# A change to a kernel

A Trainium2 kernel in raw Bass. Each change is traced through the code before it is run; then its result is given, and at the end why.

## The inputs

From the reference program:

~~~python
D_MODEL = 1024
BATCH = 1
SEQ = 512
DEPTH = 2
GRID_W = 64
CTX_LEN = 256
EPS = 1e-6
POOL_WINDOWS = (2, 4, 8, 16)
POOL_GROUPS = len(POOL_WINDOWS)
POOL_GROUP_DIM = D_MODEL // 8
POOL_WIDTH = POOL_GROUPS * POOL_GROUP_DIM
SGU_HEADS = 4
SGU_HEAD_DIM = D_MODEL // 8
SGU_WIDTH = SGU_HEADS * SGU_HEAD_DIM
CHUNK = 128
AB_IN = 2 * POOL_WIDTH + 3 * SGU_WIDTH
AB_MIX = POOL_WIDTH + SGU_WIDTH
FNET_HEADS = 4
FNET_HEAD_DIM = D_MODEL // 8
FNET_WIDTH = FNET_HEADS * FNET_HEAD_DIM
MLA_HEADS = 8
QK_NOPE = 64
QK_ROPE = 32
V_DIM = 64
Q_LORA = D_MODEL // 4
KV_LORA = D_MODEL // 8
MLA_WIDTH = MLA_HEADS * V_DIM
CD_IN = 2 * FNET_WIDTH + Q_LORA + KV_LORA + QK_ROPE + MLA_WIDTH
CD_MIX = FNET_WIDTH + MLA_WIDTH
ROPE_AXIS = QK_ROPE // 2
ROPE_BASE = 10000.0
Q_BLOCK = 128
ALPHA = (2 * DEPTH) ** 0.25
BETA = (8 * DEPTH) ** -0.25
N_EVEN = (DEPTH + 1) // 2
N_ODD = DEPTH // 2
CHUNK_2 = 64
HEAD_DIM = 64
N_HEADS_TOTAL = D_MODEL // HEAD_DIM
N_HEADS_B = N_HEADS_TOTAL // 4
def setup_inputs(seed=0):
    out = dict(first_inputs(seed))
    for name, value in second_inputs(seed + 1).items():
        if name != "x":
            out[name + "_2"] = value
    return out
def setup_inputs(seed=0):
    import zlib
    import numpy as np
    out = dict(_drawn_inputs(seed))
    spreads = {}
    factors = {'ctx': 8.0,
     'c_ctx': 5.279,
     'ab_b_mod': 8.0,
     'ab_pool_scale': 8.0,
     'ab_sgu_b': 8.0,
     'cd_b_mod': 8.0,
     'cd_q_norm': 8.0,
     'cd_kv_norm': 8.0,
     'cd_w_q_up': 6.632,
     'diff_lambda_k1_2': 8.0,
     'rel_bias_2': 2.681}
    for name, (base, spread) in spreads.items():
        noise = np.random.default_rng([zlib.crc32(name.encode()), seed]).standard_normal(out[name].shape)
        drawn = base * np.exp(spread * noise) if base else spread * noise
        out[name] = __import__('jax').numpy.asarray(drawn.astype(out[name].dtype))
    for name, factor in factors.items():
        out[name] = (out[name] * factor).astype(out[name].dtype)
    return out
~~~

## The kernel

This version passes the check below. Parts that the changes do not touch are left out, as marked.

~~~python
from contextlib import ExitStack
import math
import numpy as np
import concourse.bass as bass
from concourse import mybir
F32 = mybir.dt.float32
F32R = mybir.dt.float32r
ACT = mybir.ActivationFunctionType
ALU = mybir.AluOpType
AX = mybir.AxisListType
P = 128
D = 1024
KT = D // P
L = 512
# ... lines 15 to 18 left out
BANK = 512
# ... lines 20 to 46 left out
CD_PIECES = {n: divmod(i, 4) for i, n in enumerate((4, 6, 7, 8, 10, 12, 14, 15, 21, 22, 23, 24, 26, 27, 28, 30))}
LATE_MOD = [("ab_w_mod", c0) for c0 in range(2 * D, 3 * D, CW)] + [("cd_w_mod", c0) for c0 in range(0, 3 * D, CW)]
TAIL = 4
STARTS = {0: 0, 1: 512, 3: 896, 2: 1024}
# ... lines 51 to 56 left out
AB_STEPS.append(("end", 7))
MOD_BEHIND = {(1, 0, 0): (16,), (1, 0, 1): (17,), (1, 1, 0): (18, 19), (2, 0, 0): (20,), (2, 1, 0): (21,), (3, 0, 0): (22,), (3, 1, 0): (23,)}
for _i, _ch in enumerate((1, 2, 3, 4, 5, 8, 9)):
    if _ch < 9:
        AB_STEPS.append(("split", (2, 3, 4, 5, 8, 9)[_i]))
    for _j in range(2):
        for _r in range(2):
            AB_STEPS.append(("group", _ch, _j, _r))
            AB_STEPS += [("mod", n) for n in MOD_BEHIND.get((_ch, _j, _r), ())]
            if _ch in (4, 5) and _r == 0:
                AB_STEPS.append(("gate", _ch - 4, _j))
    AB_STEPS.append(("end", _ch))
AB_MID = [(kind, g, r) for kind in ("pool", "sgu") for r in range(2) for g in range(4)]
AB_TAIL = [("norm", "ab_x", 0), ("norm", "ab_x", 1), ("turn", "ab_x", 0), ("norm", "ab_x", 2), ("turn", "ab_x", 1), ("norm", "ab_x", 3),
           ("turn", "ab_x", 2), ("turn", "ab_x", 3), ("norm", "ab_c", 0), ("norm", "ab_c", 1)]
class Signal:
    def __init__(self, sem, step=1):
        self.sem, self.step, self.count, self.values = sem, step, 0, {}
    def mark(self, event):
        self.count += self.step
        self.values[event] = self.count
        return self.sem, self.step
    def __getitem__(self, event):
        return self.sem, self.values.get(event, 1)
    def top(self):
        return self.sem, max(1, self.count, *self.values.values(), 1)
class Tally:
    def __getattr__(self, name):
        return self
    def __call__(self, *args, **kwargs):
        return self
class Ring:
    def __init__(self, slots):
        self.slots, self.at = list(slots), 0
    def take(self):
        self.at += 1
        return self.slots[(self.at - 1) % len(self.slots)]
    def take_pair(self):
        if self.at % 2:
            self.take()
        b = self.take()
        self.take()
        return b
def weight_plan():
    plan, number = [], {}
    def add(key, *what):
        number[key] = len(plan)
        plan.append(what)
    for ch in (6, 0, 7, 1, 2, 3, 4, 5, 8, 9):
        add(("ab_in", ch), "ab_w_in", 0, "cols", ch * CW, CW, True)
    for c in range(4):
        add(("ab_out", c), "ab_w_out", 0, "rows", 256 * c, 2, True)
    for ch, (c0, n) in enumerate(CD_CHUNKS):
        add(("cd_in", ch), "cd_w_in", 0, "cols", c0, n, True)
    for c in range(2):
        add(("fnet", c), "cd_fnet_w", 0, "fnet", 256 * c, 256, True)
    for c in range(4):
        add(("cd", c), "cd_w_out", 0, "rows", 256 * c, 2, True)
    for layer in range(DEPTH):
        for f in (1, 2):
            if f == 2:
                for c, (_, pieces) in enumerate(MIX_CHUNKS):
                    add(("mix_in", layer, c), "w_in_2", layer, "pieces", pieces, CW, True)
                for c in range(4):
                    add((("mix", layer), c), "w_out_2", layer, "rows", 256 * c, 2, True)
            for c in range(FF // CW):
                add(("gate", f, layer, c), f"ffn{f}_w_gate_2", layer, "cols", c * CW, CW, True)
                add(("up", f, layer, c), f"ffn{f}_w_up_2", layer, "cols", c * CW, CW, True)
            for c in (*range(FT // 2 - 3), FT // 2 - 2, FT // 2 - 1, FT // 2 - 3):
                add((("ffn", f, layer), c), f"ffn{f}_w_down_2", layer, "rows", 256 * c, 2, True)
    return plan, number
def mix_streams():
    bands = [(h, t) for p in (0, 1) for t in range(NT) for h in (2 * p, 2 * p + 1)] + [(h, t) for t in range(NT) for h in (4, 5)]
    diffs = [(h, t) for p in (0, 1) for t in range(NT) for h in (2 * p, 2 * p + 1)]
    streams = {}
    for letter, name, items in (("a", "band_scores", bands), ("b", "band_turn", bands), ("c", "band_values", bands), ("d", "diff_scores", diffs),
                                ("e", "diff_weights", diffs), ("f", "diff_turn", diffs), ("g", "diff_values", diffs)):
        streams[letter] = [(name, i, *item) for i, item in enumerate(items)]
# ... lines 135 to 141 stand in the diff
    for c in range(2, len(MIX_CHUNKS)):
        dense.append(("chunk", c))
        if MIX_CHUNKS[c][0][0] == "V":
            dense += [("project_v", c, t, piece) for t in range(NT) for piece in range(2)]
            streams["k"] += [("keep_v", c, t) for t in range(NT)]
        else:
            dense += [("project", c, part, piece) for part in range(2) for piece in range(4)]
            streams["k"] += [("keep", c, part) for part in range(2)]
    streams["p"] = dense + [("projected",)] + [("out", t, c, h) for t in range(NT) for c in range(TAIL) for h in range(2)]
    streams["w"] = [("split", c + 1) for c in range(2, len(MIX_CHUNKS))] + [("split_out", 1), ("split_out", 2), ("split_out", 3), ("split_next",)]
    streams["x"] = [("stick_split", i) for i in range(3)]
    for letter, name, n in (("m", "assemble_norm", NT), ("l", "assemble_gain", NT), ("y", "out_end", NT), ("q", "square", NT - 1), ("r", "turn", NT - 1)):
        streams[letter] = [(name, t) for t in range(n)]
    streams["n"], streams["o"] = ([("assemble_turn", t, part) for t in range(NT)] for part in range(2))
    streams["v"] = [("widen",)]
    return streams
MIX_ENGINES = {"chunk": "pe", "project": "pe", "project_v": "pe", "keep": "act", "keep_v": "act", "projected": "pe", "out": "pe", "out_end": "act dve pool", "widen": "pe",
# ... lines 159 to 171 stand in the diff
            "xmxxlcccowwncmaalomymlnlcqcooynqrywqryr"),
    "pool": "stststmmymmqyqyqy",}
def mix_order(engine):
    at = {letter: iter([step for step in steps if engine in MIX_ENGINES[step[0]].split()]) for letter, steps in mix_streams().items()}
    order = [next(at[letter]) for letter in MIX_LETTERS[engine]]
    assert all(next(rest, None) is None for rest in at.values())
    return order
PLAN, CHUNK = weight_plan()
MIX_ORDER = {engine: mix_order(engine) for engine in MIX_LETTERS}
LATE_BAND = 20
BAND_ITEM = {(step[2], step[3]): step[1] for step in MIX_ORDER["dve"] if step[0] == "band_scores"}
DIFF_ITEM = {(step[2], step[3]): step[1] for step in MIX_ORDER["pe"] if step[0] == "diff_scores"}
def build(nc, A, out):
    ctx = ExitStack()
    names = [0]
    def sb(scope, name, shape, dt=F32):
        names[0] += 1
        return scope.enter_context(nc.sbuf_tensor(f"{name}_{names[0]}", shape, dt))
    with ctx:
        signals = []
        def signal(name, step=1):
            signals.append(Signal(ctx.enter_context(nc.semaphore(name)), step))
            return signals[-1]
        vecs_landed, ident_landed = signal("vectors_landed", 16), signal("ident_landed", 16)
        x_landed, ctx_landed = [signal(f"x_landed_{i}", 16) for i in range(NT)], signal("ctx_landed", 16)
        raw_landed = [signal(f"raw_landed_{i}", 16) for i in range(2)]
        mod_landed = [signal(f"mod_w_landed_{i}", 16) for i in range(8)]
        late_landed = [signal(f"late_mod_landed_{i}", 16) for i in range(3)]
        pool_w_landed, sgu_w_landed, sgu_b_landed = (signal(f"{n}_landed", 16) for n in ("pool_w", "sgu_w", "sgu_b"))
        pre_g_landed = signal("pre_g_landed", 16)
        count_landed, post_g_landed = signal("inv_count_landed", 16), signal("post_g_landed", 16)
        g_row_landed, b_row_landed = signal("g_row_landed", 16), signal("b_row_landed", 16)
        dft_d_landed, dft_l_landed, mla_landed = (signal(f"{n}_landed", 16) for n in ("dft_d", "dft_l", "mla"))
        band_landed, stick_landed = signal("band_bias_landed", 16), signal("stick_consts_landed", 16)
        lam_landed, dist_landed = signal("lambda_consts_landed", 16), signal("distances_landed", 16)
        stored = signal("stored", 16)
        psum_full = signal("psum_full")
        w_hi_made, silu_c_made, mod_row_made = signal("w_hi_made"), signal("silu_c_made"), signal("mod_row_made")
        scaled_act, h_hi_made, ab_kept = signal("scaled_by_act"), signal("h_hi_made"), signal("ab_kept")
        gb_silu, gate_row_made, normed = signal("gb_silu_made"), signal("gate_row_made"), signal("normed")
        cd_kept, squared, f_cs_made = signal("cd_kept"), signal("squared"), signal("f_cs_made")
        f_first_kept = signal("f_first_kept")
        v_made, k_made, q_made, keys_shared = (signal(n) for n in ("v_made", "k_made", "q_made", "keys_shared"))
        exp_made, probs_turned = signal("exp_made"), signal("probs_turned_by_act")
        silu_made, ff_hi_made, mix_kept = signal("silu_made"), signal("ff_hi_made"), signal("mix_kept")
        lam_exp, stick_copied, stick_step = signal("lambda_exp_made"), signal("stick_copied"), signal("stick_step_act")
        attn_kept = signal("attention_kept_by_act")
        ln_put = signal("ln_put")
        swap_zeroed, slots_zeroed, q_turned = signal("rope_swap_zeroed"), signal("zero_rows_made"), signal("q_rope_put")
        mod_sum_made, silu_zeroed = signal("mod_sum_made"), signal("silu_zeroed")
        cols_made, mod_made, w_lo_made = signal("cols_made"), signal("mod_made"), signal("w_lo_made")
        scale_made, part_made, h_lo_made = signal("one_plus_scale_made"), signal("scaled_by_dve"), signal("h_lo_made")
        sgu_w_turned, diag_made, v_stats = signal("sgu_w_turned"), signal("gate_diag_made"), signal("v_stats_made")
        v_normed, u_gated_made, mixed = signal("v_normed"), signal("u_gated_made"), signal("mixed")
        biased, residual, kept_dve = signal("variance_biased"), signal("residual_step"), signal("latent_kept_by_dve")
        rope_step, maxed, turned_dve = signal("rope_step"), signal("row_max_made"), signal("probs_turned_by_dve")
        summed, gated, ff_lo_made = signal("reciprocal_made"), signal("up_gated"), signal("ff_lo_made")
        stick_dve = signal("stick_step_dve")
        attn_put, lam_made, weighed = signal("attention_put"), signal("lambda_made"), signal("maps_weighed")
        biased_in, ob_step = signal("scores_biased"), signal("subln_step")
        pool_biased = signal("mean_biased_by_pool")
        consts_set, zeroed, pooled = signal("consts_set"), signal("pool_in_zeroed"), signal("pooled")
        rsqrt_made, ln_made, masked, stick_cut = (signal(n) for n in ("rsqrt_made", "ln_made", "band_masked", "stick_masked"))
        bank_of, freed = {}, {}
        psum = ctx.enter_context(nc.psum_tensor("psum", [P, 8 * BANK], F32))
        def bank(b, n=BANK, off=0):
            return psum[:, b * BANK + off:b * BANK + off + n]
        def full(event, n=BANK, off=0):
            return bank(bank_of.get(event, 0), n, off)
        def rows(event, p0, p1, n=BANK, off=0):
            b = bank_of.get(event, 0)
            return psum[p0:p1, b * BANK + off:b * BANK + off + n]
        raw = [sb(ctx, "raw", [P, 2048]) for _ in range(2)]
        w_split = [(sb(ctx, "w_hi", [P, 2048], F32R), sb(ctx, "w_lo", [P, 2048], F32R)) for _ in range(2)]
        X = sb(ctx, "X", [P, NT, D])
        probs_scope = ExitStack()
        sb(probs_scope, "first_blocks", [P, 4, L])
        probs = [sb(probs_scope, "probs", [P, LA]) for _ in range(2)]
# ... lines 250 to 345 left out
        q_c, k_c = (sb(mix, n, [P, 3, L]) for n in ("q_c", "k_c"))
# ... lines 347 to 369 left out
        for i in range(3):
            feature[i * P] = (q_a[:, i, :], 0.125)
            feature[384 + i * P] = (k_a[:, i, :], 1.0)
            feature[1920 + i * P] = (q_c[:, i, :], 0.125)
            feature[2304 + i * P] = (k_c[:, i, :], 1.0)
# ... lines 375 to 435 left out
        work_number = {event: i for i, event in enumerate(work_order)}
# ... lines 437 to 459 left out
        def sync_program(sp):
# ... lines 461 to 577 left out
            for layer in range(DEPTH):
                for s in (("ffn", 1, layer), ("mix", layer), ("ffn", 2, layer)):
# ... lines 580 to 584 left out
                    if s[0] == "mix":
# ... lines 586 to 595 left out
                        for i, name in enumerate(("q1", "k1", "q2", "k2")):
# ... lines 597 to 606 left out
        def tensor_program(pe):
            holder = {}
            rot = Ring(range(8))
            def claim(b, event):
                if b in holder:
                    pe.wait_ge(*freed.get(holder[b], (psum_full.sem, 1)))
                holder[b] = event
                bank_of[event] = b
                return b
            def done(m, event):
                m.then_inc(*psum_full.mark(event))
            def mm(o, lhsT, rhs, start, stop):
                return pe.matmul(o, lhsT, rhs, start=start, stop=stop, skip_group_check=True)
            def mm3(o, st_hi, st_lo, mv_hi, mv_lo, start, stop):
                mm(o, st_hi, mv_hi, start, False)
                mm(o, st_hi, mv_lo, False, False)
                return mm(o, st_lo, mv_hi, False, stop)
# ... lines 624 to 628 left out
            def project(event, w, j, n, hi, lo, off, width, ring):
                b = claim(ring.take(), event)
# ... lines 631 to 634 left out
            def project_tokens(event, w, n, hi, lo, t, ring):
                b = claim(ring.take(), event)
                for k in range(KT):
                    m = mm3(bank(b, n), tokens(hi, k, t * P, P), tokens(lo, k, t * P, P), w[0][:, k, :], w[1][:, k, :],
                            k == 0, k == KT - 1)
                done(m, event)
            def mod_product(n, w, b=None):
                event = ("modp", n)
                b = claim(rot.take() if b is None else b, event)
                for k in range(KT):
                    p0 = 32 * (k % 4)
                    m = mm(psum[p0:p0 + 32, b * BANK:b * BANK + CW], silu_c[:, k, :], w[:, k, :], k < 4, k > KT - 5)
                done(m, event)
            def mod_turn(n, b=None):
                event = ("modt", n)
                b = claim(rot.take() if b is None else b, event)
# ... lines 651 to 653 left out
                for j in range(2):
                    m = mm(bank(b, 2, 2 * j), mod_row[mod_turn_of(n) % 2][:, j * P:(j + 1) * P], mod_sum[:, :], True, True)
                done(m, event)
            def turn(kind, t, src, banks=None):
                for h in range(2):
                    b = claim(banks[h] if banks else rot.take(), (kind, t, h))
                    for k in range(4):
                        m = pe.transpose(bank(b, P, k * P), src[:, (4 * h + k) * P:(4 * h + k + 1) * P], ident[:, :])
                    done(m, (kind, t, h))
            def gate_row(event):
                b = claim(rot.take(), event)
                pe.wait_ge(*diag_made[event])
                done(mm(bank(b), ones[:, :], work_tile(event)[:, :], True, True), event)
            def rms_turn(s, t):
                for h in range(2):
# ... lines 669 to 671 left out
                    for j in range(4):
                        k = 4 * h + j
                        m = pe.transpose(bank(b, P, j * P), wide[1][:, k * P:(k + 1) * P], ident[:, :])
                    done(m, ("rt", s, t, h))
            def down_part(s, nk, hi, lo, c, i, off, ready, opens, halves=(0, 1)):
                w = weights((s, c))
                for h in halves:
# ... lines 679 to 681 left out
                    for kk in range(2):
                        k = 2 * c + kk
                        ready(i, k, h)
                        m = mm3(bank(b), tokens(hi, k, off, P), tokens(lo, k, off, P), w[0][:, kk, h * BANK:(h + 1) * BANK],
                                w[1][:, kk, h * BANK:(h + 1) * BANK], opens and kk == 0, False)
                return m
            def down(s, nk, hi, lo, ready, follow):
# ... lines 689 to 696 left out
                for i in range(NT):
                    order = last if i or chunks == TAIL else [last[0], last[2], last[3], last[1]]
                    for n, c in enumerate(order):
# ... lines 700 to 715 left out
            done(pe.transpose(bank(claim(0, "vecs"), NVEC), vec_rows[:, :], ident[0:NVEC, 0:NVEC]), "vecs")
            def features(p):
                for j in range(2):
                    b = claim(6 + j, ("xs", p, j))
                    for t in range(NT):
                        if p == 0:
                            pe.wait_ge(*x_landed[t]["all"])
                        m = pe.transpose(bank(b, P, t * P), X[:, t, (2 * p + j) * P:(2 * p + j + 1) * P], ident[:, :])
# ... lines 724 to 768 left out
            def close_turn(ring):
                if open_turn:
                    mod_turn(open_turn.pop(), ring.take())
            def late_product(n, w, ring):
                mod_product(n, w, ring.take())
# ... lines 774 to 776 left out
            for step in AB_STEPS:
                kind = step[0]
                if kind == "turn":
                    t = step[1]
                    turn("xt", t, CTX[:, t - NT, :], (near.take(), near.take()))
                elif kind == "v":
# ... lines 783 to 786 left out
                    if t % 2 == 0 or ch == 7:
                        b = claim(5 if ch == 6 else near.take(), ("v", ch, t + 1 if ch == 6 else t))
                    bank_of["v", ch, t] = b
                    for k in range(KT):
                        m = mm3(bank(b, CW, v_place(ch, t)), tokens(h_hi, k, t * P, P), tokens(h_lo, k, t * P, P), w[0][:, k, :], w[1][:, k, :],
# ... lines 792 to 798 left out
                elif kind == "sgu_w":
                    b = claim(near.take(), "sgu_w")
                    pe.wait_ge(*sgu_w_landed["all"])
                    for h in range(4):
                        m = pe.transpose(bank(b, P, h * P), sgu_w[:, h, :], ident[:, :])
# ... lines 804 to 817 left out
            def pool_group(g, r):
                off, n = RANGES[r]
                b = claim(mid.take(), ("pool", g, r))
                done(mm(bank(b, n), pool_w[:, g, :], pooled_in[:, g, PAD_OFF[r]:PAD_OFF[r] + n], True, True), ("pool", g, r))
            def sgu_group(hd, r):
                off, n = RANGES[r]
                b = claim(mid.take(), ("sgu", hd, r))
                for q in range(n // P):
                    m = mm(bank(b, P, q * P), v_norm[:, off // P + q, hd * P:(hd + 1) * P], sgu_wT[:, hd, :], True, True)
# ... lines 827 to 829 left out
            def out_part(s, c, i, off):
                w = weights(("ab_out", c))
                for h in range(2):
# ... lines 833 to 835 left out
                    for kk in range(2):
# ... lines 837 to 839 left out
                        m = mm3(bank(b), tokens(h_hi, k, off, P), tokens(h_lo, k, off, P), w[0][:, kk, h * BANK:(h + 1) * BANK],
# ... lines 841 to 895 left out
            def turn_q(t):
                b = claim(rot.take(), ("qt", t))
                pe.wait_ge(*kept_dve["q", t])
                for k in range(2):
                    m = pe.transpose(bank(b, P, k * P), work_tile(("q", t))[:, k * P:(k + 1) * P], ident[:, :])
                done(m, ("qt", t))
            def turn_kv(t):
                b = claim(rot.take(), ("kvt", t))
                pe.wait_ge(*kept_dve["kv", t])
                w = work_tile(("kv", t))
                pe.transpose(bank(b, P), w[:, 0:P], ident[:, :])
                done(pe.transpose(bank(b, P, P), w[:, P:2 * P], ident[:, :]), ("kvt", t))
# ... lines 908 to 927 left out
            def rope(event, src):
                b = claim(rot.take(), event)
                done(mm(bank(b), swap[:, :], src, True, True), event)
# ... lines 931 to 933 left out
            for blk in range(2):
                b = claim(rot.take(), ("qr", blk))
                for k in range(2):
                    m = mm(bank(b), q_turn[:, k, blk, :, :].rearrange("p g c -> p (g c)"), cqT[:, k, :], k == 0, k == 1)
# ... lines 938 to 940 left out
            def over_features(hd):
                for far_ in range(2):
                    b = claim(rot.take(), ("fcs", hd, far_))
                    for j in range(2):
                        t = 2 * far_ + j
                        m = mm(bank(b, 2 * P, 2 * P * j), f_in[:, hd, t * P:(t + 1) * P], dft_d[:, :], True, True)
# ... lines 947 to 951 left out
            for hd in range(4):
                if hd < 3:
                    over_features(hd + 1)
                b = claim(rot.take(), ("spec", hd))
                for odd in range(2):
                    pe.wait_ge(*f_cs_made[hd, odd])
                    for t in range(2):
                        for s in range(2):
                            m = mm(bank(b, L // 2, odd * (L // 2)), f_cs[hd % 2][:, odd, t, s * P:(s + 1) * P], dft_l[:, t, odd, s, :],
                                   t == s == 0, t == s == 1)
                done(m, ("spec", hd))
            for t in range(6):
                b = claim(rot.take(), ("vall", t))
                done(mm(bank(b), ckvT[:, t * P:(t + 1) * P], v_up[:, :], True, True), ("vall", t))
            def pair_keys(p):
                for r, (off, n) in enumerate(RANGES):
                    b = claim(rot.take(), ("keys", p, r))
                    done(mm(bank(b, n), k_up[:, p * P:(p + 1) * P], ckvT[:, off:off + n], True, True), ("keys", p, r))
            def pair_queries(p):
                b = claim(rot.take(), ("queries", p))
                for k in range(2):
                    m = mm(bank(b), q_nope[:, k, p * P:(p + 1) * P], cqT[:, k, :], k == 0, k == 1)
# ... lines 974 to 976 left out
            for c in range(2):
# ... lines 978 to 980 left out
                for j in range(2):
                    b = claim(rot.take(), ("fnet", 2 * c + j))
                    for k in range(4):
                        m = mm3(bank(b), w[0][:, k, j * P:(j + 1) * P], w[1][:, k, j * P:(j + 1) * P], spec_hi[:, k, :], spec_lo[:, k, :],
# ... lines 985 to 988 left out
            for n in range(len(seq) + 2):
                if n < len(seq):
# ... lines 991 to 1001 left out
                    for r, (off, width) in enumerate(RANGES):
                        claim(b + r, ("scores", hd, t, r))
                        m = mm(bank(b + r, width), qT[hd % 4][0:depth, t * P:(t + 1) * P], kT[hd % 4][0:depth, off:off + width], True, True)
                    done(m, ("scores", hd, t, 0))
                if 0 <= n - 1 < len(seq):
                    hd, t = seq[n - 1]
                    b = rot.take_pair()
                    for k in range(6):
# ... lines 1010 to 1013 left out
                        m = pe.transpose(bank(b + k // 4, P, (k % 4) * P), probs[(n - 1) % 2][:, k * P:(k + 1) * P], ident[:, :])
                    done(m, ("pturn", hd, t, 0))
                if 0 <= n - 2 < len(seq):
                    hd, t = seq[n - 2]
                    b = claim(rot.take(), ("pv", hd, t))
# ... lines 1019 to 1022 left out
                    for k in range(6):
                        for p0 in (0, 64):
                            m = mm(psum[p0:p0 + 64, b * BANK:b * BANK + 64], probsT[(n - 2) % 2][:, k * P + p0:k * P + p0 + 64],
# ... lines 1026 to 1031 left out
            def attn_turns():
                pe.wait_ge(*attn_put["mla", HEADS - 1, NT - 1])
                for t in range(NT):
                    b = claim(4 + t, ("attn", t))
                    for k in range(4):
                        m = pe.transpose(bank(b, P, k * P), o_mla[:, t, k * P:(k + 1) * P], ident[:, :])
# ... lines 1038 to 1045 left out
            def first_groups(s, groups, to):
                for half_ in range(2):
                    pe.wait_ge(*h_lo_made["rt", s, 2 * half_ + 1, 1])
                    for n, (event, key, j) in enumerate(groups):
# ... lines 1050 to 1070 left out
            def mixing(layer, before):
                s = ("mix", layer)
                proj, soft, stick = Ring([0, 1]), Ring([2, 3, 4]), Ring([5, 6, 7])
                first_groups(before, [(("feature", s, piece[0]), ("mix_in", layer, c), j)
                                      for c in range(2) for j, piece in enumerate(MIX_CHUNKS[c][1])], s)
                chunk = [None]
                def attend(v, h, t, b, pt):
                    for k in range(t + 1):
                        for p0 in (0, 64):
                            m = mm(psum[p0:p0 + 64, b * BANK:b * BANK + 64], pt[:, k * P + p0:k * P + p0 + 64], v[:, k, h * 64:(h + 1) * 64],
                                   k == 0, k == t)
                    return m
                def turn_probs(event, src, t):
                    b = claim(soft.take(), event)
                    for k in range(t + 1):
                        m = pe.transpose(bank(b, P, k * P), src[:, k * P:(k + 1) * P], ident[:, :])
                    done(m, event)
                def out_ready(i, k, h):
                    if h == 0 and k in (0, 3):
                        pe.wait_ge(*h_lo_made["ot", s, i, k // 3])
                    if h == 0 and k > 4 and i == 0:
                        pe.wait_ge(*h_lo_made["stick", s, k - 5])
                for step in MIX_ORDER["pe"]:
                    kind = step[0]
                    if kind == "chunk":
                        if chunk[0]:
                            end(chunk[0])
                        chunk[0] = ("mix_in", layer, step[1])
                        begin(chunk[0])
                    elif kind == "project":
                        _, c, j, piece = step
                        event, w = ("feature", s, MIX_CHUNKS[c][1][j][0], 0), weights(chunk[0])
                        b = bank_of[event] if piece else claim(proj.take(), event)
                        for k in range(2 * piece, 2 * piece + 2):
                            m = mm3(bank(b), w[0][:, k, j * P:(j + 1) * P], w[1][:, k, j * P:(j + 1) * P], h_hi[0][:, k, :], h_lo[0][:, k, :],
                                    k == 0, k == KT - 1)
                        if piece == 3:
                            done(m, event)
                    elif kind == "project_v":
                        _, c, t, piece = step
                        event, w = ("value", s, c, t), weights(chunk[0])
                        b = bank_of[event] if piece else claim(proj.take(), event)
                        for k in range(4 * piece, 4 * piece + 4):
                            m = mm3(bank(b, CW), tokens(h_hi, k, t * P, P), tokens(h_lo, k, t * P, P), w[0][:, k, :], w[1][:, k, :], k == 0,
                                    k == KT - 1)
                        if piece:
                            done(m, event)
                    elif kind == "projected":
                        end(chunk[0])
                    elif kind == "band_pair":
                        _, i, h, t = step
                        width = (t + 1) * P
                        pair = [claim(soft.take(), ("as", s, i + odd)) for odd in range(2)]
                        if t == 0:
                            pe.wait_ge(*mix_kept[s, 384 + P * (h // 2)])
                        for odd, b in enumerate(pair):
                            p0 = 64 * odd
                            done(mm(bank(b, width), q_a[p0:p0 + 64, h // 2, t * P:(t + 1) * P], k_a[p0:p0 + 64, h // 2, 0:width], True, True),
                                 ("as", s, i + odd))
                    elif kind == "band_turn":
                        _, i, h, t = step
                        pe.wait_ge(*exp_made["a", s, i])
                        turn_probs(("at", s, i), band_slot(i), t)
                    elif kind == "band_values":
                        _, i, h, t = step
                        b = claim(soft.take(), ("av", s, i))
                        if h in (0, 4):
                            pe.wait_ge(*mix_kept[s, "v", int(h == 4), t])
                        pe.wait_ge(*probs_turned["a", s, i])
                        done(attend(v_a, h, t, b, turned["a"][i % 2]), ("av", s, i))
                    elif kind == "diff_scores":
                        _, i, h, t = step
                        width = (t + 1) * P
                        for mp in range(2):
                            p0, blk = 32 * ((2 * h + mp) % 4), (2 * h + mp) // 4
                            b = claim(soft.take(), ("bs", s, i, mp))
                            if h % 2 == t == mp == 0:
                                pe.wait_ge(*mix_kept[s, 1408 + P * blk])
                            done(mm(bank(b, width), q_b[p0:p0 + 32, blk, t * P:(t + 1) * P], k_b[p0:p0 + 32, blk, 0:width], True, True), ("bs", s, i, mp))
                    elif kind == "diff_turn":
                        _, i, h, t = step
                        pe.wait_ge(*weighed["sum", s, i])
                        turn_probs(("bt", s, i), map0[i % 2], t)
                    elif kind == "diff_values":
                        _, i, h, t = step
                        b = claim(soft.take(), ("bv", s, i))
                        if h == 0:
# ... lines 1158 to 1176 stand in the diff
                        b = claim(stick.take(), ("csum", s, h, kt))
                        if kt == 0:
                            pe.wait_ge(*stick_cut[s, h])
                            pe.wait_ge(*stick_landed[layer])
                        m = mm(bank(b, L - kt * P), tri[:, :], soft_[:, STARTS[kt]:STARTS[kt] + L - kt * P], True, kt == 3)
                        for k2 in range(kt + 1, NT):
                            m = mm(bank(b, L - k2 * P, (k2 - kt) * P), ones[:, :], soft_[:, STARTS[k2]:STARTS[k2] + L - k2 * P], False, k2 == 3)
                        done(m, ("csum", s, h, kt))
                    elif kind == "stick_value_pair":
                        h = step[1]
                        pair = [claim(stick.take(), ("cv", s, h + odd)) for odd in range(2)]
                        pe.wait_ge(*mix_kept[s, "v", 1 if h < 2 else 2, NT - 1])
                        pe.wait_ge(*stick_step["weights", s, h])
                        pe.wait_ge(*stick_step["weights", s, h + 1])
                        for kt in range(NT):
                            for odd, b in enumerate(pair):
                                p0 = 64 * odd
                                m = mm(psum[p0:p0 + 64, b * BANK + kt * P:(b + 1) * BANK], v_c[:, kt, (h + odd) * 64:(h + odd + 1) * 64],
                                       stick_ring[odd][1][:, STARTS[kt]:STARTS[kt] + L - kt * P], kt == 0, kt == 3)
                                if kt == 3:
                                    done(m, ("cv", s, h + odd))
                    elif kind == "widen":
                        soft.slots = soft.slots + stick.slots
                    elif kind == "assemble_turn":
                        _, t, part = step
                        k0, k1 = ((0, 3), (3, 5))[part]
                        b = claim(soft.take(), ("ot", s, t, part))
                        if part == 0:
                            pe.wait_ge(*attn_put["a", s, max(BAND_ITEM[h, t] for h in range(6))])
                        else:
                            pe.wait_ge(*ob_step["done", s, t])
                        for k in range(k0, k1):
                            m = pe.transpose(bank(b, P, (k - k0) * P), o_tok[:, t, k * P:(k + 1) * P], ident[:, :])
                        done(m, ("ot", s, t, part))
                    elif kind == "out":
                        _, t, c, h = step
                        if c == h == 0:
                            soft.slots, soft.at = ([2, 3, 4, 5, 6, 7], [4, 5, 6, 7], [6, 7], [0, 1])[t], 0
                        if t == h == 0:
                            pe.wait_ge(*w_lo_made[s, c])
                        m = down_part(s, KT, h_hi, h_lo, c, t, t * P, out_ready, c == 0, (h,))
                        if h == 1 and c == TAIL - 1:
                            done(m, ("y", s, t))
                        elif h == 1 and t == NT - 1:
                            done(m, ("tail", s, c))
                        if h == 1 and t == NT - 1:
                            end((s, c))
                    elif kind == "turn":
                        rms_turn(s, step[1])
                rot.at = 0
            before = "cd"
            for layer in range(DEPTH):
                ffn(1, layer, before, True)
                mixing(layer, ("ffn", 1, layer))
                ffn(2, layer, ("mix", layer), layer + 1 < DEPTH)
                before = ("ffn", 2, layer)
        def scalar_program(act):
            def spare_free(key):
                s = key[0]
                if s == "ab_out":
                    act.wait_ge(*h_lo_made["pool", 3, 1])
                elif s == "cd":
                    act.wait_ge(*psum_full["queries", 3])
                    act.wait_ge(*rope_step["rope", 1])
                elif s[0] == "mix":
                    act.wait_ge(*h_lo_made["stick", s, 2])
                else:
                    act.wait_ge(*psum_full["chunk", s, 2 * (slot_of[key] - 2) + 1])
            def split_hi(key):
                c = CHUNK[key]
                nk, n = shape_of(c)
                act.wait_ge(*raw_landed[c % 2][c])
                if slot_of[key] < 2 and slot_before[key]:
                    act.wait_ge(*psum_full["used", slot_before[key]])
                elif slot_of[key] > 1:
                    spare_free(key)
                act.activation(split_tiles(key)[0][:, 0:nk * n], raw[c % 2][:, 0:nk * n], ACT.Copy).then_inc(*w_hi_made.mark(key))
# ... lines 1254 to 1464 left out
            def pair_keys(p):
                if p > 1:
                    act.wait_ge(*psum_full["scores", 2 * p - 3, NT - 1, 0])
                for r, (off, n) in enumerate(RANGES):
                    event = ("keys", p, r)
                    for hd in (2 * p, 2 * p + 1):
                        p0 = 64 * (hd % 2)
                        copy(kT[hd % 4][p0:p0 + NOPE, off:off + n], event, rows(event, p0, p0 + NOPE, n), k_made, (hd, r))
                    freed[event] = k_made[hd, r]
            def pair_queries(p):
                event = ("queries", p)
                for hd in (2 * p, 2 * p + 1):
                    p0 = 64 * (hd % 2)
                    copy(qT[hd % 4][p0:p0 + NOPE, :], event, rows(event, p0, p0 + NOPE), q_made, ("head", hd))
# ... lines 1479 to 1518 left out
            def first_groups(before, sinks, split_after):
                for half_ in range(2):
                    for n, sink in enumerate(sinks):
# ... lines 1522 to 1557 left out
            def mixing(layer, before):
                s = ("mix", layer)
                def put(c0, half_, off, n):
                    dst, scale = feature[c0]
                    event = ("feature", s, c0, half_)
                    copy(dst[:, off:off + n], event, full(event, n), mix_kept, (s, c0), scale=scale)
                sinks = [lambda half_, c0=c0: put(c0, half_, *HALVES[half_]) for c in range(2) for c0, _ in MIX_CHUNKS[c][1]]
                first_groups(before, sinks, CHUNK["mix_in", layer, 2])
                for step in MIX_ORDER["act"]:
# ... lines 1567 to 1577 left out
                    elif kind == "keep_v":
                        _, c, t = step
                        event, n = ("value", s, c, t), MIX_CHUNKS[c][0][1]
                        for dst, to, off, width in values[n]:
                            copy(dst[:, t, to:to + width], event, full(event, width, off), mix_kept, (s, "v", n, t))
# ... lines 1583 to 1610 left out
                    elif kind == "stick_scores":
# ... lines 1612 to 1614 left out
                        for part, (o, n) in enumerate(((0, 512), (512, 512), (1024, 256))):
                            for odd in range(2):
                                event = ("cs", s, h + odd, part)
                                copy(stick_ring[odd][1][:, o:o + n], event, full(event, n), stick_copied, (s, h + odd, part))
                    elif kind == "stick_log":
# ... lines 1620 to 1630 left out
                    elif kind == "stick_values":
                        h = step[1]
                        p0 = 64 * (h % 2)
                        event = ("cv", s, h)
                        copy(q_c[p0:p0 + 64, h // 2, :], event, rows(event, p0, p0 + 64), stick_step, ("values", s, h))
                    elif kind == "stick_split":
# ... lines 1637 to 1641 left out
                        act.activation(main_hi[:, 5 + i, :], q_c[:, i, :], ACT.Copy).then_inc(*h_hi_made.mark(("stick", s, i)))
                    elif kind == "assemble_turn":
                        _, t, part = step
                        k0, k1 = ((0, 3), (3, 5))[part]
                        event, n = ("ot", s, t, part), k1 - k0
# ... lines 1647 to 1668 left out
        def vector_program(dve):
# ... lines 1670 to 1909 left out
            for n, event in enumerate(AB_MID):
# ... lines 1911 to 2011 left out
            def fold_tokens(hd):
# ... lines 2013 to 2017 left out
                for odd, op in enumerate((ALU.add, ALU.subtract)):
                    dve.tensor_tensor(f_cs[hd % 2][:, odd, :, :].rearrange("p t n -> p (t n)"), f_first[hd % 2][:, :], full(event),
                                      op).then_inc(*f_cs_made.mark((hd, odd)))
# ... lines 2021 to 2097 left out
            def first_groups(before, sinks, split_after):
                for half_ in range(2):
                    for n, sink in enumerate(sinks):
# ... lines 2101 to 2127 left out
            def mixing(layer, before):
# ... lines 2129 to 2143 left out
                for step in MIX_ORDER["dve"]:
# ... lines 2145 to 2217 left out
                    elif kind == "stick_abs":
# ... lines 2219 to 2223 left out
                    elif kind == "stick_mask":
# ... lines 2225 to 2229 left out
                    elif kind == "stick_sums":
                        _, h, kt = step
                        z = stick_ring[h % 2][1]
                        event, width, o = ("csum", s, h, kt), L - kt * P, STARTS[kt]
                        if kt == 0:
                            dve.wait_ge(*stick_cut[s, h])
                        dve.wait_ge(*psum_full[event])
                        dve.tensor_tensor(z[:, o:o + width], z[:, o:o + width], full(event, width), ALU.subtract).then_inc(*stick_dve.mark(("sums", s, h, kt)))
                        freed[event] = stick_dve["sums", s, h, kt]
# ... lines 2239 to 2253 left out
                    elif kind == "assemble_turn":
                        _, t, part = step
                        k0, k1 = ((0, 3), (3, 5))[part]
                        event, n, at = ("ot", s, t, part), k1 - k0, slice(t * P, (t + 1) * P)
# ... lines 2258 to 2265 left out
                        dve.tensor_tensor(ov, ov, sub_g[:, :].unsqueeze(1).broadcast_to([P, 4, 64]), ALU.mult).then_inc(*ob_step.mark(("done", s, t)))
                    elif kind == "stick_split":
                        i = step[1]
                        split_lo_of(("stick", s, i), main_lo[:, 5 + i, :], q_c[:, i, :], main_hi[:, 5 + i, :])
# ... lines 2270 to 2282 left out
        def gpsimd_program(pool):
# ... lines 2284 to 2293 left out
            for g, window in enumerate(POOL_WINDOWS):
# ... lines 2295 to 2305 left out
                for r, (off, n) in enumerate(RANGES):
# ... lines 2307 to 2343 left out
            for layer in range(DEPTH):
                for s in (("ffn", 1, layer), ("mix", layer), ("ffn", 2, layer)):
# ... lines 2346 to 2349 left out
                    if s[0] == "mix":
                        pool.wait_ge(*band_landed[layer])
                        pool.memset(band_bias[0:64, :, 192:256], NEG).then_inc(*masked.mark(s))
                        for step in MIX_ORDER["pool"]:
                            if step[0] == "stick_mask":
# ... lines 2355 to 2359 left out
                                for kt in range(NT):
                                    o = STARTS[kt]
# ... lines 2362 to 2439 left out
~~~

## The check

Each version is built for the chip and then run in the instruction-level simulator with its race detector on. The run must end, and the outputs must be finite and agree with the reference within bounds. A version can fail by a data race, a semaphore race, a deadlock, NaN or inf, wrong values, a read of memory that it has not written, or a refusal by the build. The simulator fills memory that was never written with NaN and refuses most reads of bytes that still belong to an earlier tile. The race detector takes semaphore waits and drains, with what follows from them, as order. Queue order serves between TensorE's matmuls and transposes, except in the row-tile case below; on another engine it does not order a compute instruction's write after an earlier compute instruction's read, whatever the distance. It also counts as data races, when nothing orders them, two engines on one PSUM bank and 32-partition quadrant, reads included; two matmuls from different row tiles of one tiling mode into one bank and quadrant; and two Pool instructions in which different Q7 cores both read or both write the same 16 partitions, the cores being counted from each operand's start partition. A wait on an engine's compute instruction covers its earlier compute instructions. Most reads of SBUF or PSUM bytes last written under another tensor's name are refused, padding included.

## Change 1, to the kernel above

~~~diff
--- before.py
+++ after.py
@@ -135,7 +135,7 @@
     streams["a"] = [step for i in range(0, len(bands), 2) for step in [("band_pair", *streams["a"][i][1:]), *streams["a"][i:i + 2]]]
     for letter, heads in (("s", (0, 2, 4)), ("t", (1, 3, 5))):
         streams[letter] = [step for h in heads for step in
-                           [("stick_scores", h)] * (letter == "s") + [("stick_abs", h), ("stick_log", h), ("stick_mask", h)] +
+                           ([("stick_part", h, part) for part in range(3)] + [("stick_scores", h)]) * (letter == "s") + [("stick_abs", h), ("stick_log", h), ("stick_mask", h)] +
                            [("stick_sums", h, kt) for kt in range(NT)] + [("stick_exp", h)] + [("stick_value_pair", h)] * (letter == "s") +
                            [("stick_values", h)]]
     dense, streams["k"] = [], []
@@ -159,13 +159,13 @@
                "split": "act dve", "split_out": "act dve", "stick_split": "act dve", "split_next": "act dve",
                "band_pair": "pe", "band_scores": "act dve", "band_turn": "pe act", "band_values": "pe dve",
                "diff_scores": "pe act dve", "diff_weights": "dve", "diff_turn": "pe act", "diff_values": "pe act",
-               "stick_scores": "pe act", "stick_abs": "dve", "stick_log": "act", "stick_mask": "dve pool", "stick_sums": "pe dve",
+               "stick_part": "pe", "stick_scores": "act", "stick_abs": "dve", "stick_log": "act", "stick_mask": "dve pool", "stick_sums": "pe dve",
                "stick_exp": "act", "stick_value_pair": "pe", "stick_values": "act", "assemble_norm": "dve pool", "assemble_gain": "dve", "assemble_turn": "pe act dve",
                "square": "act dve pool", "turn": "pe act dve"}
 MIX_LETTERS = {
-    "pe": ("vsaappppbppbppppappbbppppcpcappppppppppcbcppcppttbppssbpdtpptppdfppadpssppsppcpppbpsfbpppccpppabppppcppdpbafbdpppppcssgt"
-            "tgttpffgdpcsspdpppcsdfsppbbpppgappppfdggfdppdfpfdgpgpppfcdggppfdgcstbfdbggastfdccttssfabbsccabbgnfgccbbpcpaogcppnppppppn"
-            "bobppppppccooprpppnpppppppprppppr"),
+    "pe": ("vppspspsaapbpbppppappbbppppcpcappppppppppcbcppcppttbppssbpdtpptppdfppadpssppsppcpppbpspspsfbpccpppabppppcppdpbafbdpppppc"
+           "ssgttgttpffgdpcsspdpppcsdfspspsbbpppgappppfdggfdppdfpfdgpgpppfcdggppfdgcstbfdbggastfdccttssfabbsccabbgnfgccbbpcpaogcppnp"
+           "pppppnbobppppppccooprpppnpppppppprppppr"),
     "act": ("saawkkatkkabbwkswkkaabbkbwkaakbkbddktfwsskkwkatsbadfksbkktwkkababdkdbgwfaktggffdksawkstsddtsbbfgkkfdgdgfwddggakfffaxgggf"
             "ddkwbfggxbfaaddtsbbfaastbbxngaafbgbwownyagaonbbqyoonqyrwqryr"),
     "dve": ("aataswaaawsccwtcacctwastsdtetddsswacewatssaatecccwdeadasscettttwdscsdcewdtseetaasddeeddewecddcseetdaatsdttcesscwaaeccaan"
@@ -1158,19 +1158,19 @@
                             pe.wait_ge(*mix_kept[s, "v", 3, t])
                         pe.wait_ge(*probs_turned["b", s, i])
                         done(attend(v_b, h, t, b, turned["b"][i % 2]), ("bv", s, i))
-                    elif kind == "stick_scores":
-                        h = step[1]
-                        for part, (tiles, o) in enumerate((((0,), 0), ((1, 3), 512), ((2,), 1024))):
-                            pair = [claim(stick.take(), ("cs", s, h + odd, part)) for odd in range(2)]
-                            if part == 0:
-                                pe.wait_ge(*mix_kept[s, 2304 + P * (h // 2)])
-                            for kt in tiles:
-                                for odd, b in enumerate(pair):
-                                    p0 = 64 * odd
-                                    m = mm(bank(b, L - kt * P, STARTS[kt] - o), k_c[p0:p0 + 64, h // 2, kt * P:(kt + 1) * P],
-                                           q_c[p0:p0 + 64, h // 2, kt * P:L], True, True)
-                                    if kt == tiles[-1]:
-                                        done(m, ("cs", s, h + odd, part))
+                    elif kind == "stick_part":
+                        _, h, part = step
+                        tiles, o = (((0,), 0), ((1, 3), 512), ((2,), 1024))[part]
+                        pair = [claim(stick.take(), ("cs", s, h + odd, part)) for odd in range(2)]
+                        if part == 0:
+                            pe.wait_ge(*mix_kept[s, 2304 + P * (h // 2)])
+                        for kt in tiles:
+                            for odd, b in enumerate(pair):
+                                p0 = 64 * odd
+                                m = mm(bank(b, L - kt * P, STARTS[kt] - o), k_c[p0:p0 + 64, h // 2, kt * P:(kt + 1) * P],
+                                       q_c[p0:p0 + 64, h // 2, kt * P:L], True, True)
+                                if kt == tiles[-1]:
+                                    done(m, ("cs", s, h + odd, part))
                     elif kind == "stick_sums":
                         _, h, kt = step
                         soft_ = stick_ring[h % 2][0]
~~~

### Trace

1. Hunks in order.
 - `mix_streams`: stream "s" gains three ("stick_part", h, part) steps before each ("stick_scores", h), for h = 0, 2, 4. Stream "t" is unchanged.
 - `MIX_ENGINES`: "stick_part" goes to pe. "stick_scores" moves from "pe act" to "act". The "pe" letter string is respelled.
 - `tensor_program.mixing`: the part loop becomes one step per part. It touches the stick ring (banks 5, 6, 7), `k_c`, `q_c`, psum_full events ("cs", s, h+odd, part) and the wait on `mix_kept`.

2. Letter counts, since `assert all(next(rest, None) is None ...)` must hold.
 - PE's "s" steps per head pair are 3 parts + 4 sums + 1 value pair = 8, so 24. They were 1 + 4 + 1 = 6, so 18.
 - The string changes in three places. "vsaappppbppb" becomes "vppspspsaapbpb", with s 1 to 3 and p 6 to 6. "bpsfbpppcc" becomes "bpspspsfbpcc", with s 1 to 3 and p 4 to 4. "csdfsppbb" becomes "csdfspspsbb", with s 2 to 4 and p 2 to 2.
 - That adds 6 s and no p. The a, b, f and c letters stay in place among themselves.
 - Is each tripled s really a score step? Between the first and second expansions the string holds s in "ss", "ss" and "s": 4 sums and the pair. Between the second and third it holds "ss", "ss" and the s of "csdf": again 4 sums and the pair. The last five s close h = 4. The assert holds, and each triple falls on parts 0, 1, 2.

3. Other engines: ACT keeps one "stick_scores" per pair, DVE still starts at "stick_abs", and Pool keeps "stick_mask". Their strings are unchanged and their counts match.

4. Body of one step. Part 0: tiles (0,), o = 0, width 512. Part 1: kt 1 at 512 - 512 = 0, width 384, then kt 3 at 896 - 512 = 384, width 128. Part 2: kt 2 at 0, width 256. Nothing crosses a bank. Claims on the ring of three: part 0 takes two banks, part 1 the third and the first again, part 2 the other two. The wait on `mix_kept` stays with part 0, and later parts follow it on PE's queue. ACT's marks run in ACT's order, so the wait on k_c's put covers puts issued before it.

5. Bank reuse and row tiles. Part 1's second claim takes the bank of part 0, odd 0, so row tile 64 writes where row tile 0 wrote. `pe.wait_ge(*freed.get(holder[b], ...))` waits for ACT's copy of that event, which itself needs the first matmul complete. Within one pair the two row tiles have different banks. Part 1's two matmuls share a row tile and use disjoint columns. Both start, so per the Trainium skill's PSUM page the second clears bits only, not data. No collision appears.

6. Does a projection group left open across a score step break? `project` takes `b = bank_of[event] if piece else claim(proj.take(), event)`, in banks 0 and 1. A start in banks 5 to 7 clears bits only in its own bank, so the sum stays intact.

7. The new hazard: projection steps now stand between the parts, while ACT's single "stick_scores" needs all parts. Suppose a p between parts waits for an ACT step that ACT issues after that "s". Then PE and ACT wait on each other. Each expansion needs a count.

8. p #1 is ("chunk", 2), #2 and #3 are pieces 0 and 1 of token tile 0, and #4 is piece 0 of token tile 1. The chunk needs the split of chunk 2. Stream "w" starts at `("split", c + 1)` with c = 2, hence chunk 3, and `first_groups(before, sinks, CHUNK["mix_in", layer, 2])` handles chunk 2 before any step of MIX_ORDER on ACT. The body of `first_groups` is left out, but its call precedes the loop. The two piece 0 claims each wait on an earlier phase's holder. ACT's first "s" then gets its six events. No cycle.

9. Second expansion, h = 2. "p" totals 9 per chunk: dense chunks 2 to 11 make 90, plus 1 "projected" and 32 "out" = 123. About 49 or 50 p precede part 0. Chunk steps sit at #1, #10, #19, #28, #37, #46, #55, so the p here belong to chunk 7 (#46 to #54), whose weights were awaited at #46. Project steps are #47 on. A claim falls at #51: part 1 of a feature chunk, or token tile 2 of a V chunk.

10. What ACT has freed by then. Its string up to the fifth s (log, exp and values of h = 0 being the second to fourth) reads "saawkkatkkabbwkswkkaabbkbwkaakbkbddktfwsskkwkats": 15 k. Chunks 2 to 6 must supply V0, V1, and the a, b and c features that steps before or at this point read (`q_a`/`k_a` for heads 2 and 3, the first `q_b`/`k_b`, and `q_c`/`k_c` for h = 2). That is 2 V chunks and 3 feature chunks: 4 + 4 + 6 = 14 keeps. The 15th is chunk 7's first.
 - If chunk 7 holds features, #51 takes the bank of chunk 6's last claim, already kept by k14 at latest.
 - If it holds V, #51 takes token tile 0's bank, kept by k15. k15 is ahead of the fifth s.

11. Does k15 itself wait on something behind a part? It needs #48 (V) or #50 (features). In the latter case #50 stands at latest between parts 0 and 1, and part 0's two claims need only earlier holders. Part 1's claim needs ACT's "s", which follows k15. So #50 is issued first, and no cycle closes. The "f" and "b" after part 2 stood after the old block too.

12. Third expansion, h = 4. Chunk 10 opens at #73, ahead of part 0 in old and new order. #74 sits between parts 0 and 1, and #75 between 1 and 2. Only #74 claims, taking a bank from chunk 9. ACT's k before its ninth s number 24, and 4 follow, of 28 in all (4 V chunks × 4 + 6 feature chunks × 2). Chunks 10 and 11 need at least 4, so at most 24 belong to chunks up to 9: all kept first. If the index is one higher, neither p claims. This closes too.

13. Semaphore values. `psum_full.mark` counts in issue order, and events are looked up by name, so values shift consistently. Cs events stay in part, odd order, the order of ACT's copies. ACT's overwrite of `stick_ring[odd][1]` follows a cs event that still comes after the previous "stick_value_pair" in PE's queue. The Trainium skill's TensorE page says matmuls complete in program order, so that cover holds.

14. Weighing. No operand, shape or bank pairing changes; only PE's order does. The riskiest new access is chunk 7's claim of a projection bank between score parts. It closes on ACT's `keep` letters standing ahead of its "s". The remaining risk lies in left-out bodies such as `first_groups` and ACT's lines before its score copies. The forecast is a pass.

Verdict before the run: it passes the check (chance of passing: 91 in 100).

### Result

The version passed the check. It also gave the right result on a Trainium2 chip.

## Why change 1 passed

A near version deadlocked:

~~~text
DeadlockException: Deadlock detected!
simulate(): machine quiescent with 28 timeline(s) still parked — deadlock:
  core 0 I-16903: parked on SemWait { wait: SyncWait { sync_type: semaphore, id: 136, ant_name: Some("psum_full"), wait_mode: sem_ge_imm, wait_value: Some(415), wait_reg: None }, receive_overhead_ns: 8 }
  core 0 I-20241: parked on SemWait { wait: SyncWait { sync_type: semaphore, id: 160, ant_name: Some("stick_copied"), wait_mode: sem_ge_imm, wait_value: Some(6), wait_reg: None }, receive_overhead_ns: 7 }
[cut]
~~~

From that version to this one:

~~~diff
--- before.py
+++ after.py
@@ -164,5 +164,5 @@
                "square": "act dve pool", "turn": "pe act dve"}
 MIX_LETTERS = {
-    "pe": ("vaapspspspbppbppppappbbppppcpcappppppppppcbcppcppttbppssbpdtpptppdfppadpssppsppcpppbpspspsfbpccpppabppppcppdpbafbdpppppc"
+    "pe": ("vppspspsaapbpbppppappbbppppcpcappppppppppcbcppcppttbppssbpdtpptppdfppadpssppsppcpppbpspspsfbpccpppabppppcppdpbafbdpppppc"
            "ssgttgttpffgdpcsspdpppcsdfspspsbbpppgappppfdggfdppdfpfdgpgpppfcdggppfdgcstbfdbggastfdccttssfabbsccabbgnfgccbbpcpaogcppnp"
            "pppppnbobppppppccooprpppnpppppppprppppr"),
~~~

The code places the risk in bank 5. PE's string opens with `v`, and "widen" runs `soft.slots = soft.slots + stick.slots`, so `band_pair` and the score parts share banks 5, 6 and 7 from the start.

This version's `vppspspsaa` issues all three parts before the band pairs. The parts claim banks 5 and 6, 7 and 5, then 6 and 7. The two band pairs then claim 2, 3, 4 and 5. Bank 5's holder by then is ("cs", s, 1, 1). ACT's string starts `saaw`, so ACT copies and frees it first.

The near version's `vaapspsps` lets the second pair take bank 5 for ("as", s, 3) first. Part 0's `claim(stick.take(), ...)` then waits for that event to be freed. DVE's `aatas` has handled only two band items when `t` (`stick_abs`, h = 1) needs score copies. ACT's leading `s` waits for scores that PE has not issued.

The message fits: one timeline is parked on `stick_copied` at 6, the count of one pair's copies and likely DVE; one on `psum_full` at 415, likely ACT. PE's own wait is cut from the message.

The deciding rule is in the code: `claim` waits for the bank's last holder to be freed, and each engine follows its letter string.

The trace in hindsight. The forecast was right; The counts hold: 18 to 24 "s" steps, 49 p before the second expansion, 73 before the third, 15 k before ACT's fifth s and 24 before its ninth, 28 in all.

Steps 8 to 12 close the projection cycles, but step 7 asks only about p between the parts. No step notices that `v` widens the soft ring at once or that the second `a` must follow the parts that claim bank 5. Step 14 names chunk 7's claim as riskiest, while the near version broke at the band pairs.

Steps 8 to 12 rest partly on the left-out `MIX_CHUNKS`, and step 8 on `first_groups`. The pass settles those order doubts in the simulator, and the chip run was right too.

To carry over. When one step is split and moved in an engine's order, list for every bank ring that shares slots with it the holder at each new claim, and check that the engine freeing that holder is not itself waiting, in its own order, for the moved step.
